# A change to a kernel

A Trainium2 kernel in raw Bass. Each change is traced through the code before it is run; then its result is given, and at the end why.

## The inputs

From the reference program:

~~~python
D_MODEL = 1024
BATCH = 1
SEQ = 1024
DEPTH = 1
DEC_BATCH = 8
DEC_SEQ = 1
PAST_LEN = 2048
PAGE_SIZE = 128
HEAD_DIM = 64
NSA_HEADS = 8
NSA_GROUPS = 2
HPG = NSA_HEADS // NSA_GROUPS
ROT_DIM = HEAD_DIM // 4
ROPE_THETA = 500000.0
CMP_BLK = 32
CMP_STRIDE = 16
CMP_HID = HEAD_DIM
SLC_BLK = 64
N_SEL = 16
WINDOW = 512
Q_BLK = 128
HG_HEADS = 4
HG_FDIM = 128
HG_IDIM = 128
HG_CHUNK = 64
D_FF = 2816
CONV_W = 3
EPS = 1e-6
NEG = -1e30
NSA_WIDTH = NSA_HEADS * HEAD_DIM
KV_WIDTH = NSA_GROUPS * HEAD_DIM
HG_FWIDTH = HG_HEADS * HG_FDIM
HG_IWIDTH = HG_HEADS * HG_IDIM
IN_SPLITS = (NSA_WIDTH, KV_WIDTH, KV_WIDTH, KV_WIDTH, KV_WIDTH, KV_WIDTH, KV_WIDTH, 3 * NSA_HEADS,
             HG_FWIDTH, HG_FWIDTH, HG_IWIDTH, HG_IWIDTH, D_MODEL, D_MODEL)
N_IN = sum(IN_SPLITS)
kernel_name = 'nsa_hgrn2_gated_hybrid_step'
~~~

The reference program's inputs, by name, type and shape:

~~~text
x_prompt: float32 [1, 1024, 1024]
x_sample: float32 [8, 1, 1024]
cache_cmp_k: float32 [1, 160, 128, 2, 64]
cache_cmp_v: float32 [1, 160, 128, 2, 64]
cache_slc_k: float32 [1, 160, 128, 2, 64]
cache_slc_v: float32 [1, 160, 128, 2, 64]
cache_win_k: float32 [1, 8, 512, 2, 64]
cache_win_v: float32 [1, 8, 512, 2, 64]
state_hgrn: float32 [1, 8, 4, 128, 128]
state_ffn_conv: float32 [1, 8, 2, 2816]
page_table: int32 [8, 16]
c_prompt: float32 [1, 1024]
c_sample: float32 [8, 1024]
ada_w: float32 [1, 1024, 6144]
ada_b: float32 [1, 6144]
norm_attn: float32 [1, 1024]
norm_ffn: float32 [1, 1024]
w_in: float32 [1, 1024, 5400]
q_gain: float32 [1, 64]
k_gain: float32 [1, 3, 64]
cmp_w1: float32 [1, 2, 2048, 64]
cmp_w2: float32 [1, 2, 64, 64]
cmp_pe: float32 [1, 2, 32, 64]
hg_lb: float32 [2, 512]
hg_norm: float32 [1, 128]
w_br_nsa: float32 [1, 512, 1024]
w_br_hg: float32 [1, 512, 1024]
w_out: float32 [1, 1024, 1024]
w_up: float32 [1, 1024, 5632]
conv_w: float32 [1, 3, 2816]
conv_b: float32 [1, 2816]
w_down: float32 [1, 2816, 1024]
~~~

## The kernel

This version passes the check below. Parts that the changes do not touch are left out, as marked.

~~~python
import math
import numpy as np
import concourse.bass as bass
import concourse.mybir as mybir
F32 = mybir.dt.float32
F32R = mybir.dt.float32r
BF16 = mybir.dt.bfloat16
I32 = mybir.dt.int32
U32 = mybir.dt.uint32
U8 = mybir.dt.uint8
ALU = mybir.AluOpType
ACT = mybir.ActivationFunctionType
AX = mybir.AxisListType
P = 128
D = 1024
KT = D // P
SEQ = 1024
NB = 8
TOK = SEQ + NB
TT = SEQ // P
CH = TOK // 3
HD = 64
NH = 8
NG = 2
HPG = NH // NG
CMP_STRIDE = 16
NSUB_P = SEQ // CMP_STRIDE
NC_P = NSUB_P - 1
# ... lines 29 to 36 left out
NS_S = PAST // SLC + 1
WIN = 512
HGH = 4
DFF = 2816
FT = DFF // P
EPS = 1e-6
X3 = 4128
# ... lines 44 to 48 left out
class Core:
    pass
class Unit:
    def __init__(self, kind, t, h, lo, n, last):
        self.kind, self.t, self.h, self.lo, self.n, self.last = kind, t, h, lo, n, last
# ... lines 54 to 57 left out
        self.sem, self.base, self.n, self.per = sem, 0, 0, None
    def link(self, eng, ins):
        self.n += 1
        ins.then_inc(self.sem, 1)
        eng.wait_ge(self.sem, self.base + self.n)
    def enter(self, i, per):
        self.before = self.base + self.n
# ... lines 65 to 71 left out
    add = np.zeros((P, 2, P), np.float32)
# ... lines 73 to 106 left out
def allocate(nc):
# ... lines 108 to 122 left out
    s.ring, s.ring_short = region("ring", 8192)
    s.work, s.work_short = region("work", 25904)
    s.ident = sb("ident", [P, P], F32)
    s.identb = sb("identb", [P, P], BF16)
    s.ones = sb("ones", [P, P], F32)
    s.add = sb("add", [P, 2, P], BF16)
# ... lines 129 to 138 left out
    s.psall = nc.alloc_psum_tensor("psall", [P, 8 * 512], F32)
    s.ps = [s.psall[:, 512 * i:512 * (i + 1)] for i in range(8)]
    s.stage_sems = []
    def sem(name):
        s.stage_sems.append(nc.alloc_semaphore(name))
        return s.stage_sems[-1]
    s.sem = sem
# ... lines 146 to 148 left out
    s.oN = view(s.work, 0, 4, TOK)
    s.oH = view(s.work, 4128, 4, TOK)
    s.qT = view(s.work, 8256, 4, TOK)
    s.ksT = view(s.work, 12384, TOK)
    s.kwT = view(s.work, 13416, TOK)
    s.vkv = view(s.work, 14448, TT + 1, 2, P)
    s.vhi = view(s.work, 16752, TT + 1, 512)
    s.gates = view(s.work, 21360, TT + 1, 24)
    s.kcT = view(s.work, 21576, NB + 1, P)
    s.vc = view(s.work, 22728, NB + 1, P)
    return s
def wait(eng, sem, value):
    if not isinstance(value, int) or value > 0:
        eng.wait_ge(sem, value)
def recycle(nc, s):
    nc.clear_and_free_semaphores(s.stage_sems)
    nc.all_engine_barrier()
    s.stage_sems.clear()
def view(t, start, *shape):
    n = 1
    for x in shape:
        n *= x
# ... lines 171 to 177 stand in the diff
def high(eng, hi, src):
    return eng.tensor_copy(hi, src)
def low(eng, lo, src, hi):
    return eng.tensor_tensor(lo, src, hi, ALU.subtract)
def product(pe, out, w, x, first, last):
    pe.matmul(out, w[0], x[0], start=first, stop=False)
    pe.matmul(out, w[0], x[1], start=False, stop=False)
    return pe.matmul(out, w[1], x[0], start=False, stop=last)
class Norm:
    def __init__(self, s, name, A, shift, t, lo, sq, logs, rstd, part, banks):
        self.s, self.A, self.shift, self.t, self.lo = s, A, shift, t, lo
        self.sq, self.logs, self.rstd, self.part, self.banks = sq, logs, rstd, part, banks
        self.squared, self.summed, self.rstd_ready = (s.sem(f"{name}_{x}") for x in ("squared", "summed", "rstd"))
        self.scaled, self.hi_ready, self.ready = (s.sem(f"{name}_{x}") for x in ("scaled", "hi", "ready"))
    def square(self, act, k):
        wait(act, self.summed, k - 1)
        act.activation(self.sq[k % 2], self.s.xT[:, k, :], ACT.Square).then_inc(self.squared, 1)
    def sum(self, pe, k):
        pe.wait_ge(self.squared, k + 1)
        for c in range(3):
            last = pe.matmul(self.s.ps[self.banks[c]][:, 0:CH], self.s.ones[:, :], self.sq[k % 2][:, c * CH:(c + 1) * CH],
                             start=(k == 0), stop=(k == KT - 1))
        last.then_inc(self.summed, 1)
    def root(self, act):
        s = self.s
        act.wait_ge(self.summed, KT)
        for c in range(3):
            last = act.activation(self.logs[:, c * CH:(c + 1) * CH], s.ps[self.banks[c]][:, 0:CH], ACT.Ln,
                                  bias=s.eps[:, 0:1], scale=1.0 / D)
        s.act_chain.link(act, last)
        act.activation(self.rstd, self.logs, ACT.Exp, scale=-0.5).then_inc(self.rstd_ready, 1)
        act.wait_ge(self.rstd_ready, 1)
    def take_high(self, act):
        s = self.s
        for k in range(KT):
            act.wait_ge(self.scaled, k + 1)
            act.activation(s.hT[:, k, 0:SEQ], self.t[:, k, 0:SEQ], ACT.Identity,
                           bias=s.mod[:, self.shift + k, 0:1]).then_inc(self.hi_ready, 1)
    def scale_and_take_low(self, v):
        s, ch, t = self.s, self.s.dve_chain, self.t
        dec = slice(SEQ, TOK)
        part = self.part
        ch.link(v, v.tensor_tensor(part, s.xT[:, :, dec], self.A[:, :, 1:NB + 1], ALU.mult))
# ... lines 221 to 224 left out
        def take_low(k):
            v.wait_ge(self.hi_ready, k + 1)
            v.scalar_tensor_tensor(out=self.lo[:, k, 0:SEQ], in0=t[:, k, 0:SEQ], scalar=s.mod[:, self.shift + k, 0:1],
                                   in1=s.hT[:, k, 0:SEQ], op0=ALU.add, op1=ALU.subtract).then_inc(self.ready, 1)
# ... lines 229 to 234 left out
def stage_modulation(nc, s, T, norm, projections):
    x_tm = view(s.work, 0, TT + 1, D)
    rows = view(s.work, 9216, P)
# ... lines 238 to 250 left out
    with nc.Block() as block:
        @block.sync
        def _(sp):
            sp.dma_start(s.ident[:, :], T["c_ident"]).then_inc(c_in, 16)
            sp.dma_start(c_tm[0:1, :], T["c_prompt"]).then_inc(c_in, 16)
            sp.dma_start(c_tm[1:NB + 1, :], T["c_sample"]).then_inc(c_in, 16)
            for n in range(PANELS):
                wait(sp, panel_used, n - 3)
# ... lines 259 to 267 left out
        def _(act):
            act.dma_start(rows[0:48, :], T["ada_b"][0].rearrange("(r p) -> r p", p=P)).then_inc(x_in, 16)
            act.dma_start(rows[48:56, :], T["norm_attn"][0].rearrange("(r p) -> r p", p=P)).then_inc(x_in, 16)
            act.dma_start(rows[56:64, :], T["norm_ffn"][0].rearrange("(r p) -> r p", p=P)).then_inc(x_in, 16)
            act.dma_start(rows[64:72, :], T["hg_lb"].rearrange("a (r p) -> (a r) p", p=P)).then_inc(x_in, 16)
            act.dma_start(rows[72:73, :], T["hg_norm"]).then_inc(x_in, 16)
# ... lines 274 to 282 left out
            for g in range(1, NGRP, 2):
                t, half = g // 2, g % 2
# ... lines 285 to 295 left out
        def _(pe):
# ... lines 297 to 314 left out
            for g in range(NGRP):
                t, half = g // 2, g % 2
# ... lines 317 to 338 left out
        def _(v):
# ... lines 340 to 353 left out
            for g in range(0, NGRP, 2):
                t, half = g // 2, g % 2
# ... lines 356 to 368 left out
    ch = s.dve_chain
# ... lines 370 to 375 left out
        self.raw = [view(home[g % 2], 4096, KT, w) for g, (_, w) in enumerate(self.groups)]
        self.hi, self.lo = ([short[g % 2](at, KT, w) for g, (_, w) in enumerate(self.groups)] for at in (0, 4096))
# ... lines 378 to 389 left out
def stage_token_major(nc, s, T, weights, norm):
    groups, raw, w_hi, w_lo, w_loaded = weights.groups, weights.raw, weights.hi, weights.lo, weights.loaded
# ... lines 392 to 403 left out
    normed, turned, turn_read = s.sem("t_normed"), s.sem("t_turned"), s.sem("t_turn_read")
# ... lines 405 to 407 left out
    with nc.Block() as block:
# ... lines 409 to 448 left out
            def turn(u):
                g, t = u // NT, u % NT
                if u < 0 or g > 2:
                    return
                n = rows_of(t)
                pe.wait_ge(normed, u + 1)
                if u >= 2:
                    pe.wait_ge(turn_read, u - 1)
                out = s.ps[6 + u % 2]
                if g == 0:
                    for j in range(HPG):
                        last = pe.transpose(out[:, j * P:j * P + n], qn[u % 3][0:n, j * P:(j + 1) * P],
                                            s.ident[0:n, 0:n])
                else:
                    at = 256 if g == 1 else 0
                    last = pe.transpose(out[:, 0:n], qn[u % 3][0:n, at:at + P], s.ident[0:n, 0:n])
                last.then_inc(turned, 1)
# ... lines 466 to 543 left out
        def _(v):
# ... lines 545 to 551 left out
            for u in range(3 * NT):
# ... lines 553 to 558 left out
                if g == 0:
                    kinds, heads, gain, out = NG, HPG, 0, qn[u % 3]
                elif g == 1:
                    kinds, heads, gain, out = 2, NG, 1, qn[u % 3]
                else:
                    kinds, heads, gain, out = 1, NG, 3, qn[u % 3]
# ... lines 565 to 572 left out
                shape = (n, kinds, heads, HD)
# ... lines 574 to 601 left out
def stage_compress(nc, s, T):
    rows = [view(s.ring, 2048 * a, CMP_STRIDE, P) for a in range(2)]
    pairs = [view(s.ring, 4096 + 2048 * a, NG, 8, P) for a in range(2)]
# ... lines 605 to 618 left out
    turned, mixed, made = s.sem("c_turned"), s.sem("c_mixed"), s.sem("c_made")
# ... lines 620 to 644 left out
    with nc.Block() as block:
        @block.sync
        def _(sp):
# ... lines 648 to 657 left out
            for a, src in enumerate((T["p_ck"], T["p_cv"])):
                sp.dma_start(rows[a][0:NSUB_P].rearrange("p t c -> p (t c)"),
                             src[0, 0].rearrange("(n t) g d -> n (t g d)", t=CMP_STRIDE)).then_inc(prompt_in[a], 16)
        @block.gpsimd
        def _(pool):
            pool.wait_ge(idx_ready, 1)
            for b in range(NB):
                for a, src in enumerate((T["cache_cmp_k"], T["cache_cmp_v"])):
                    pool.wait_ge(turned, 4 * (2 * b + a) + 4)
# ... lines 667 to 671 left out
        def _(pe):
            pe.wait_ge(small, 160)
            pe.transpose(s.ps[6][:, 0:32], pe_rows[0:32, :], s.ident[0:32, 0:32]).then_inc(pe_terms, 1)
# ... lines 675 to 682 left out
            def turn(q, a, n):
                pe.wait_ge(*((prompt_in[a], 16) if isinstance(q, int) and q == 0 else (rows_in[a], 16 * q)))
                for bank in range(4):
                    wait(pe, evac_a if bank % 2 else evac_v, 2 * (2 * q + a - 1) + bank // 2 + 1)
                    for j in range(4):
                        last = pe.transpose(s.ps[bank][:, j * P:j * P + n], rows[a][0:n, 4 * bank + j, :],
                                            s.ident[0:n, 0:n])
                    last.then_inc(turned, 1)
            def mix(q, a, n):
                pe.wait_ge(evac_a, 2 * (2 * q + a) + 2)
                pe.wait_ge(evac_v, 2 * (2 * q + a) + 2)
                wait(pe, summed, 2 * q + a - 1)
# ... lines 695 to 698 left out
            def make(q, a, n):
                m = n - 1
                pe.wait_ge(gelu, 2 * q + a + 1)
                wait(pe, placed, 2 * q + a - 1)
# ... lines 703 to 711 left out
        def evacuate(eng, copy, done, banks):
            def run(q, a, n):
                wait(eng, mixed, 2 * q + a - 1)
                for bank in banks:
                    eng.wait_ge(turned, 4 * (2 * q + a) + bank + 1)
                    src = view(s.ps[bank], 0, 2, 2, P)
# ... lines 718 to 724 left out
        def _(act):
            act.wait_ge(pe_terms, 1)
            def lift_gelu(q, a, n):
                m = n - 1
                act.wait_ge(mixed, 2 * q + a + 1)
                wait(act, summed, 2 * q + a - 1)
                src = view(s.ps[4 + a], 0, NG, P)
                act.activation(lifted[a][0:HD, :, 0:m], src[HD:P, :, 1:n], ACT.Identity,
                               bias=pe_h[0:HD, a:a + 1]).then_inc(lift, 1)
                act.wait_ge(summed, 2 * q + a + 1)
                wait(act, made, 2 * q + a - 1)
                act.activation(act_h[a][0:HD, :, 0:m], hid[a][0:HD, :, 0:m], ACT.Gelu_apprx_tanh).then_inc(gelu, 1)
            act.wait_ge(pe_read, 2)
            pipeline(act, evacuate(act, lambda o, i: act.activation(o, i, ACT.Copy), evac_a, (1, 3)), lift_gelu, nothing)
        @block.vector
        def _(v):
# ... lines 741 to 746 left out
            v.tensor_copy(view(s.work, X3 + 256, 32), s.ps[6][:, 0:32]).then_inc(pe_read, 1)
            v.wait_ge(pe_terms, 2)
            v.tensor_copy(pe_h[0:HD, :], s.ps[7][0:HD, 0:2]).then_inc(pe_read, 1)
            def add(q, a, n):
                m = n - 1
                v.wait_ge(lift, 2 * q + a + 1)
                wait(v, gelu, 2 * q + a - 1)
                src = view(s.ps[4 + a], 0, NG, P)
                v.tensor_tensor(hid[a][0:HD, :, 0:m], src[0:HD, :, 0:m], lifted[a][0:HD, :, 0:m],
                                ALU.add).then_inc(summed, 1)
            def place(q, a, n):
                m = n - 1
                v.wait_ge(made, 2 * q + a + 1)
                if a == 0:
                    keys = s.kcT.rearrange("p q n -> p (q n)")
                    for g in range(NG):
                        half = slice(g * HD, (g + 1) * HD)
                        last = v.tensor_copy(keys[half, bass.ds(q * P, m)], s.ps[6][half, g * P:g * P + m])
                else:
                    values = s.vc.rearrange("p q n -> p (q n)")
                    last = v.tensor_copy(values[0:m, bass.ds(q * P, P)], s.ps[7][0:m, 0:P])
# ... lines 768 to 822 stand in the diff
            sp.dma_start(cmp_add_f, T["c_cmp_add"]).then_inc(masks_in, 16)
# ... lines 824 to 999 stand in the diff
    buf = [view(s.ring, 2048 * i, 16, P) for i in range(BUFS)]
    of = [(b + 2) % BUFS for b in range(NB)]
    win_keys = [view(s.ring, 512 * b, 4, P) for b in range(NB)]
    win_vals = [view(s.ring, 4096 + 512 * b, 4, P) for b in range(NB)]
    keysT = [view(s.work, 8256 + 2048 * i, 16, P) for i in range(2)]
    win_keysT = [view(s.work, 8256 + 512 * b, 4, P) for b in range(NB)]
    scT = view(s.work, 12384, 16, ROWS)
    prT = view(s.work, 13408, 16, ROWS)
    win_scT, win_prT = view(s.work, 15544, 4, ROWS), view(s.work, 15800, 4, ROWS)
    rows = view(s.work, X3, 2048)[0:ROWS]
    Y = X3 + 2048
    qbd = view(s.work, Y, ROWS)
    knew = view(s.work, Y + 64, 2, NB)
    gate = view(s.work, Y + 80, 3)[0:ROWS]
    own = view(s.work, Y + 88, NB)[0:ROWS]
    over = view(s.work, Y + 96, NS_S)
# ... lines 1016 to 1020 left out
    grp = view(s.work, Y + 448, NB * NG)
# ... lines 1022 to 1031 left out
    turned, evac_v, evac_a = s.sem("d_turned"), s.sem("d_evac_v"), s.sem("d_evac_a")
# ... lines 1033 to 1036 left out
    o_rows = view(s.work, X3, NB, P)[0:NH]
    O = s.psall[0:NH, 6 * 512:8 * 512].rearrange("p (b c) -> p b c", c=P)
    with nc.Block() as block:
        @block.sync
        def _(sp):
            for b in range(NB):
                sp.dma_start(win_keys[b], T["cache_win_k"][0, b].rearrange("(p t) g d -> p t (g d)", t=4)).then_inc(wk_in, 16)
            sp.dma_start(gate, T["gate_rows"].rearrange("b (h c) -> (b h) c", c=3)).then_inc(small, 16)
# ... lines 1045 to 1051 left out
        def _(pool):
            def gather(src, b):
                pool.indirect_dma_start(
                    out=buf[of[b]].rearrange("p t c -> p (t c)"), out_offset=None,
                    in_=src[0].rearrange("n (j t) g d -> (n j) (t g d)", t=CMP_STRIDE),
                    in_offset=bass.IndirectOffsetOnAxis(ap=s.gidx[:, b:b + 1], axis=0)).then_inc(buf_in[of[b]], 16)
            for b in range(NB):
                if b >= 2:
                    pool.wait_ge(turned, 4 * (b - 1))
                gather(T["cache_slc_k"], b)
            for b in range(NB):
                if b < BUFS:
                    pool.wait_ge(turned, NB + 4 * (b + BUFS + 1))
# ... lines 1065 to 1068 left out
        def _(pe):
# ... lines 1070 to 1076 left out
            def turn_keys(src, chunks, first):
                for c in range(chunks):
                    for k in range(4):
                        last = pe.transpose(s.ps[(first + c) % 4][:, k * P:(k + 1) * P], src[:, 4 * c + k, :], s.ident[:, :])
                    last.then_inc(turned, 1)
# ... lines 1082 to 1120 left out
            steps = (compressed_rows, compressed_weights, importance, window_rows, window_weights)
# ... lines 1122 to 1155 left out
            head = lambda w, b: w[:, b * NH:(b + 1) * NH]
# ... lines 1157 to 1187 left out
        def _(act):
            ch = s.act_chain
            exps = [0]
# ... lines 1191 to 1197 left out
            copy = lambda o, i: act.activation(o, i, ACT.Copy)
# ... lines 1199 to 1324 left out
    raw = [view(s.ring, 2048 * i + 1024, KT, P) for i in range(2)]
# ... lines 1326 to 1331 left out
    X = [view(s.work, 21360 + 1024 * i, SEQ) for i in range(2)]
    AT = view(s.work, 23408, TT, P)
    kdT = view(s.work, 24432, TT, P)
    o_tm = view(s.work, 21360 + 1024, TT, P)
    masks = view(s.work, 25456, 256).bitcast(U8).rearrange("p (l n) -> p l n", l=8)
    st = view(s.work, 25712, 192)
    lb, om, e2, most = (st[:, 4 * i:4 * i + 4] for i in (0, 1, 2, 4))
    dec, dec_d, ssq, rstd, lnv = (st[:, 24 + 8 * i:32 + 8 * i] for i in range(5))
    od, sqd, lnd, rstd_d, part = (st[:, 64 + 8 * i:72 + 8 * i] for i in range(5))
# ... lines 1341 to 1345 left out
    diff, exped, x_ready = s.sem("g_diff"), s.sem("g_exped"), s.sem("g_x_ready")
# ... lines 1347 to 1637 left out
        self.raw = [view(t, at + 2048, 2, KT, P) for t, at in ((s.ring, 0), (s.work, 16512))]
        self.hi, self.lo = ([short(at + o, 2, KT, P) for short, at in ((s.ring_short, 0), (s.work_short, 16512))]
                            for o in (0, 2048))
# ... lines 1641 to 1643 left out
        for branch, c in enumerate((C_GA, C_GB)):
# ... lines 1645 to 1649 left out
    raw, w_hi, w_lo, loaded = gate_weights.raw, gate_weights.hi, gate_weights.lo, gate_weights.loaded
# ... lines 1651 to 1653 left out
    part = view(s.work, 23696, TOK)
# ... lines 1655 to 1769 left out
    raw = [view(s.ring, 2048 * i + 1024, KT, P) for i in range(2)]
    w_hi, w_lo = ([s.ring_short(2048 * i + at, KT, P) for i in range(2)] for at in (0, 1024))
    part = view(s.ring, 4096, NB)
# ... lines 1773 to 1859 left out
        self.raw = [view(s.ring, 4096 * f + 2048, 2, KT, P) for f in range(2)]
        self.split = [[s.ring_short(4096 * f + 2048 * i, 2, KT, P) for i in range(2)] for f in range(2)]
        self.rows = view(s.work, 19208, DFF)
# ... lines 1863 to 1866 left out
        for part in range(2):
# ... lines 1868 to 1875 left out
    hi, lo = s.hT, s.work_short(0, KT, TOK)
# ... lines 1877 to 1883 left out
    rows = up_weights.rows
# ... lines 1885 to 1892 left out
    buf_out, turned, copied, out = s.sem("f_buf_out"), s.sem("f_turned"), s.sem("f_copied"), s.sem("f_out")
# ... lines 1894 to 1896 left out
    def groups(eng, body, per=None, ch=None):
# ... lines 1898 to 2127 left out
    turned, done = s.sem("o_turned"), [s.sem("o_done_v"), s.sem("o_done_a")]
# ... lines 2129 to 2203 left out
    for name, shape in _OUTS:
# ... lines 2205 to 2215 left out
~~~

## The check

Each version is built for the chip and then run in the instruction-level simulator with its race detector on. The run must end, and the outputs must be finite and agree with the reference within bounds. A version can fail by a data race, a semaphore race, a deadlock, NaN or inf, wrong values, a read of memory that it has not written, or a refusal by the build. The simulator fills memory that was never written with NaN and refuses most reads of bytes that still belong to an earlier tile.

## Change 1, to the kernel above

~~~diff
--- before.py
+++ after.py
@@ -171,7 +171,7 @@
     v = t[:, start:start + n]
     if len(shape) == 1:
         return v
-    names = "abcd"[:len(shape)]
+    names = "abcdef"[:len(shape)]
     return v.rearrange(f"p ({' '.join(names)}) -> p {' '.join(names)}", **dict(zip(names, shape)))
 def bc(ap, shape):
     return ap.to_broadcast(list(shape))
@@ -768,55 +768,89 @@
                 last.then_inc(placed, 1)
             pipeline(v, evacuate(v, v.tensor_copy, evac_v, (0, 2)), add, place)
 def stage_prompt_attention(nc, s, T):
-    prob = [view(s.ring, 1024 * i, 1024) for i in range(2)]
-    probT = [view(s.ring, 2048 + 1024 * i, 1024) for i in range(2)]
-    o_tm = [view(s.ring, 4096 + 512 * i, 512) for i in range(2)]
-    part = view(s.ring, 5120, 512)
-    top = view(s.ring, 5632, 2, 8)
-    total = view(s.ring, 5648, 4, 8)
-    coef = view(s.ring, 5680, 8)
+    PROB = 6656
+    prob = view(s.ring, 0, PROB)
+    cmp_prob = view(s.ring, PROB, NH, HD)
+    kx = [s.ring_short(PROB + 512, SEQ), s.work_short(24136, SEQ)]
+    ka = [s.work_short(12384, SEQ), s.work_short(13416, SEQ)]
+    k_raw = [s.ksT, s.kwT]
+    split_T = [[s.work_short(1024 * i + 512 * part, 512) for part in range(2)] for i in range(3)]
+    cmp_mul = view(s.work, 3072, TT, HD)
+    o_low = view(s.work, 3584, 512)
+    HALF = TT // 2
+    values = [s.work_short(at, HALF, 2, NG, 2, HD) for at in (X3, 14448)]
+    v_late = view(s.work, 0, HALF, 2, P)
+    q_split = [[s.work_short(6176 + 1024 * i + 512 * part, HPG, P) for part in range(2)] for i in range(2)]
     cmp_add = view(s.work, 23880, 256).bitcast(BF16).rearrange("p (t n) -> p t n", t=TT)
-    cmp_add_f = view(s.ring, 6144, TT, HD)
-    cmp_mul = view(s.ring, 6656, TT, HD)
+    cmp_add_f = view(s.ring, 0, TT, HD)
+    vc_short = s.work_short(25160, NG, 2, HD)
+    top = view(s.work, 25416, 4)
+    total = view(s.work, 25420, 4, HPG)
+    recip = view(s.work, 25436, 4, HPG)
+    cmp_top = view(s.work, 25452, NH)
+    cmp_total = view(s.work, 25460, NH)
+    k_rounded = s.ring_short(2048, 2, SEQ)
     score = [s.psall[:, 1024 * i:1024 * (i + 1)] for i in range(2)]
     turn_ps = [s.ps[4], s.ps[5]]
     out_ps = [s.ps[6], s.ps[7]]
     masks_in, mask_cast, window_out = s.sem("a_masks"), s.sem("a_mask_cast"), s.sem("a_window_out")
-    scored, maxed, exped, masked = s.sem("a_scored"), s.sem("a_maxed"), s.sem("a_exped"), s.sem("a_masked")
-    turned, pv, combined = s.sem("a_turned"), s.sem("a_pv"), s.sem("a_combined")
-    moved = [s.sem("a_moved_v"), s.sem("a_moved_a")]
-    units = []
+    v_high, v_low, v_copied, k_round, k_low_x, k_low_a, k_high = (
+        s.sem(f"a_{n}") for n in ("v_high", "v_low", "v_copied", "k_round", "k_low_x", "k_low_a", "k_high"))
+    vc_high, vc_split = s.sem("a_vc_high"), s.sem("a_vc_split")
+    q_high_p, q_high_a, q_low_p, q_low_v = (s.sem(f"a_{n}") for n in ("q_high_p", "q_high_a", "q_low_p", "q_low_v"))
+    scored, maxed, exped, inverted, normed = (s.sem(f"a_{n}") for n in ("scored", "maxed", "exped", "inverted", "normed"))
+    cmp_masked, cmp_inverted, cmp_normed = s.sem("a_cmp_masked"), s.sem("a_cmp_inverted"), s.sem("a_cmp_normed")
+    turned, high_done, low_done, pv = s.sem("a_turned"), s.sem("a_high"), s.sem("a_low"), s.sem("a_pv")
+    o_half, o_done, o_moved = s.sem("a_o_half"), s.sem("a_o_done"), s.sem("a_o_moved")
+    units, tiles, items = [], [], []
+    at = 0
     for t in range(TT):
-        units.append(Unit(kind=0, t=t, h=0, lo=0, n=TT // 2, last=True))
-        for kind in (1, 2):
-            for h in range(NH):
-                lo = 0 if kind == 1 else max(0, t - WIN // P)
-                units.append(Unit(kind=kind, t=t, h=h, lo=lo, n=t + 1 - lo, last=h == NH - 1))
-        if t:
-            units.insert(len(units) - 8, Unit(kind=3, t=t - 1, h=0, lo=0, n=4, last=False))
-    units.append(Unit(kind=3, t=TT - 1, h=0, lo=0, n=4, last=False))
-    chunk = real = 0
-    for u in units:
-        u.chunks = []
-        width = 8 if u.kind == 0 else u.n
-        for c0 in range(0, width, 4):
-            u.chunks.append((chunk, c0, min(4, width - c0)))
-            chunk += 1
-        u.branch = 3 * u.t + u.kind
-        if u.kind < 3:
-            u.i = real
-            real += 1
-    scored_units = [u for u in units if u.kind < 3]
-    def done_chunks(c):
-        return c // 2 + 1
-    def steps():
-        ahead = 2
-        for u in units:
-            nxt = None
-            if u.kind < 3:
-                nxt = scored_units[ahead] if ahead < len(scored_units) else None
-                ahead += 1
-            yield u, nxt
+        for g in range(NG):
+            for kind in (1, 2):
+                u = Core()
+                u.t, u.g, u.kind, u.pair = t, g, kind, 2 * t + g
+                u.lo = 0 if kind == 1 else max(0, t - WIN // P)
+                u.n = t + 1 - u.lo
+                u.index, u.first = len(units), len(tiles)
+                keys = ([None] if kind == 2 else []) + list(range(u.lo, t + 1))
+                for c in keys:
+                    tiles.append((u, c))
+                u.last = len(tiles) - 1
+                size = HPG * u.n * P
+                at = 0 if at + size > PROB else at
+                u.at, u.end = at, at + size
+                at += size
+                u.freed = max([w.last + 1 for w in units if w.at < u.end and u.at < w.end], default=0)
+                u.items = ([("cmp", u, 0)] if kind == 2 and g == 0 else []) + [("head", u, j) for j in range(HPG)]
+                items += u.items
+                units.append(u)
+    number = {(kind, u.index, j): i for i, (kind, u, j) in enumerate(items)}
+    pair_items = [max(number[x[0], x[1].index, x[2]] for u in units if u.pair == p for x in u.items) for p in range(2 * TT)]
+    pair_first = [min(u.first for u in units if u.pair == p) for p in range(2 * TT)]
+    pair_last = [max(u.last for u in units if u.pair == p) for p in range(2 * TT)]
+    heads_before = [sum(k == "head" for k, _, _ in items[:i]) for i in range(len(items) + 1)]
+    plan = []
+    AHEAD = 7
+    nxt = q_next = 0
+    def issue():
+        nonlocal nxt, q_next
+        kind, u, j = items[nxt]
+        while q_next < 2 * TT and q_next <= u.pair + 1 and (q_next < 2 or pair_items[q_next - 2] < nxt):
+            plan.append(("queries", q_next))
+            q_next += 1
+        plan.append(("score", nxt))
+        nxt += 1
+    for i, (u, c) in enumerate(tiles):
+        while nxt < len(items) and items[nxt][1].index <= u.index:
+            issue()
+        for _ in range(2):
+            if nxt < len(items) and items[nxt][1].first <= i + AHEAD and items[nxt][1].freed <= i:
+                issue()
+        plan.append(("tile", i))
+    def place(u):
+        return 512 - P * ((u.n + 1) // 2) if u.n > 4 else 0
+    def probability(u, j):
+        return prob[:, u.at + j * u.n * P:u.at + (j + 1) * u.n * P]
     with nc.Block() as block:
         @block.sync
         def _(sp):
@@ -824,176 +858,293 @@
             sp.dma_start(cmp_mul, T["c_cmp_mul"]).then_inc(masks_in, 16)
         @block.gpsimd
         def _(pool):
+            for kind in range(2):
+                pool.tensor_copy(kx[kind][HD:P, :], k_raw[kind][HD:P, 0:SEQ]).then_inc(k_round, 1)
+                pool.tensor_copy(k_rounded[0:HD, kind, :], k_raw[kind][0:HD, 0:SEQ]).then_inc(k_round, 1)
+            def queries(p):
+                g, cols, buf = p % 2, slice(p // 2 * P, (p // 2 + 1) * P), q_split[p % 2]
+                half = slice(g * HD, (g + 1) * HD)
+                if p >= 2:
+                    pool.wait_ge(scored, pair_items[p - 2] + 1)
+                pool.tensor_copy(buf[0][half], s.qT[half, :, cols]).then_inc(q_high_p, 1)
+                pool.wait_ge(q_high_p, p + 1)
+                pool.tensor_tensor(buf[1][half], s.qT[half, :, cols], buf[0][half], ALU.subtract).then_inc(q_low_p, 1)
+                pool.wait_ge(q_low_p, p + 1)
+            def normalise(i):
+                kind, u, j = items[i]
+                if kind == "cmp":
+                    pool.wait_ge(exped, i + 1)
+                    pool.tensor_tensor(cmp_prob, cmp_prob, bc(cmp_mul[:, u.t, :].unsqueeze(1), (P, NH, HD)),
+                                       ALU.mult).then_inc(cmp_masked, 1)
+                    pool.wait_ge(cmp_inverted, u.t + 1)
+                    pool.tensor_tensor(cmp_prob, cmp_prob, bc(cmp_total.unsqueeze(2), (P, NH, HD)),
+                                       ALU.mult).then_inc(cmp_normed, 1)
+                    return
+                column = (u.g * HPG + j) * 3 + u.kind
+                pool.wait_ge(inverted, heads_before[i] + 1)
+                p = probability(u, j)
+                pool.tensor_scalar(p, p, recip[:, u.index % 4, j:j + 1], s.gates[:, u.t, column:column + 1],
+                                   ALU.mult, ALU.mult).then_inc(normed, 1)
+            queries(0)
+            queries(1)
+            pool.wait_ge(k_round, 4)
+            for part, raw in enumerate((s.vkv[:, 0:HALF], v_late)):
+                pool.wait_ge(v_high, part + 1)
+                heads = raw.rearrange("p c k (g d) -> p (c k) g d", g=NG)
+                packed = values[part].rearrange("p c k g x d -> p (c k) g x d")
+                pool.tensor_tensor(packed[:, :, :, 0, :], heads, packed[:, :, :, 1, :], ALU.subtract).then_inc(v_low, 1)
             for new, old in ((T["s_wk"], T["cache_win_k"]), (T["s_wv"], T["cache_win_v"])):
                 pool.dma_start(new[0, :, 0:WIN - 1].rearrange("b t g d -> b (t g d)"),
                                old[0, :, 1:WIN].rearrange("b t g d -> b (t g d)")).then_inc(window_out, 16)
+            heads = cmps = 0
+            for what, i in plan:
+                if what == "queries" and i >= 2:
+                    pool.wait_ge(v_low, 2)
+                    wait(pool, normed, heads)
+                    wait(pool, cmp_normed, cmps)
+                    queries(i)
+                elif what == "score":
+                    normalise(i)
+                    heads += items[i][0] == "head"
+                    cmps += items[i][0] == "cmp"
+            pool.wait_ge(o_done, 2 * TT)
+            pool.tensor_copy(s.oN[:, 3, 0:SEQ], s.qT[:, 3, 0:SEQ]).then_inc(o_moved, 1)
+            pool.wait_ge(o_moved, 1)
             pool.wait_ge(window_out, 32)
         @block.tensor
         def _(pe):
-            def scores(u):
-                wait(pe, exped, u.i - 1)
-                ps = score[u.i % 2]
-                if u.kind == 0:
+            def scores(i):
+                kind, u, j = items[i]
+                wait(pe, exped, i - 1)
+                ps, cols = score[i % 2], slice(u.t * P, (u.t + 1) * P)
+                if kind == "cmp":
                     for g in range(NG):
                         pe.matmul(ps[:, 512 * g:512 * g + 256], s.identb[:, :],
                                   bc(cmp_add[:, u.t, :].unsqueeze(1), (P, HPG, HD)), start=True, stop=False)
+                    for h in range(HPG):
+                        for g in range(NG):
+                            last = pe.matmul(ps[:, 512 * g + h * HD:512 * g + h * HD + NC_P],
+                                             s.qT[g * HD:(g + 1) * HD, h, cols],
+                                             s.kcT[g * HD:(g + 1) * HD, 0, 0:NC_P], start=False, stop=(h == HPG - 1))
+                    last.then_inc(scored, 1)
+                    return
+                pe.wait_ge(q_low_p, u.pair + 1)
+                pe.wait_ge(q_low_v, u.pair + 1)
+                keys = (kx if u.g else ka)[u.kind - 1]
+                q_hi, q_lo = (part[:, j, :] for part in q_split[u.pair % 2])
+                begin = place(u)
+                for c0, c1 in ((0, u.n),) if u.n <= 4 else ((0, (u.n + 1) // 2), ((u.n + 1) // 2, u.n)):
+                    diag, far = c1 == u.n, u.kind == 2 and u.t >= WIN // P and c0 == 0
+                    out = ps[:, begin + c0 * P:begin + c1 * P]
+                    moving = keys[:, (u.lo + c0) * P:(u.lo + c1) * P]
+                    pe.matmul(out, q_hi, moving, start=True, stop=False)
+                    last = pe.matmul(out, q_lo, moving, start=False, stop=not (diag or far))
+                    if far:
+                        last = pe.matmul(ps[:, begin:begin + P], s.identb[:, :], s.add[:, 1, :], start=False, stop=not diag)
+                    if diag:
+                        last = pe.matmul(ps[:, begin + (u.n - 1) * P:begin + u.n * P], s.identb[:, :], s.add[:, 0, :],
+                                         start=False, stop=True)
+                last.then_inc(scored, 1)
+            def turn(i):
+                u, c = tiles[i]
+                if i == u.first:
+                    pe.wait_ge(normed, HPG * (u.index + 1))
+                wait(pe, low_done, i - 1)
+                if c is None:
+                    pe.wait_ge(cmp_normed, u.t + 1)
                     for j in range(HPG):
-                        for g in range(NG):
-                            last = pe.matmul(ps[:, 512 * g + j * HD:512 * g + j * HD + NC_P],
-                                             s.qT[g * HD:(g + 1) * HD, j, u.t * P:(u.t + 1) * P],
-                                             s.kcT[g * HD:(g + 1) * HD, 0, 0:NC_P], start=False,
-                                             stop=(j == HPG - 1))
+                        last = pe.transpose(turn_ps[i % 2][0:NC_P, j * P:(j + 1) * P],
+                                            cmp_prob[:, u.g * HPG + j, 0:NC_P], s.ident[:, :])
                 else:
-                    g, j = u.h // HPG, u.h % HPG
-                    keys = s.ksT if u.kind == 1 else s.kwT
-                    for c0 in range(0, u.n, 4):
-                        c1 = min(u.n, c0 + 4)
-                        diag = c1 == u.n
-                        far = u.kind == 2 and u.t >= WIN // P and c0 == 0
-                        last = pe.matmul(ps[:, c0 * P:c1 * P], s.qT[g * HD:(g + 1) * HD, j, u.t * P:(u.t + 1) * P],
-                                         keys[g * HD:(g + 1) * HD, (u.lo + c0) * P:(u.lo + c1) * P],
-                                         start=True, stop=not (diag or far))
-                        if far:
-                            last = pe.matmul(ps[:, 0:P], s.identb[:, :], s.add[:, 1, :], start=False, stop=not diag)
-                        if diag:
-                            last = pe.matmul(ps[:, (u.n - 1) * P:u.n * P], s.identb[:, :], s.add[:, 0, :],
-                                             start=False, stop=True)
-                last.then_inc(scored, 1)
+                    for j in range(HPG):
+                        last = pe.transpose(turn_ps[i % 2][:, j * P:(j + 1) * P],
+                                            probability(u, j)[:, (c - u.lo) * P:(c - u.lo + 1) * P], s.ident[:, :])
+                last.then_inc(turned, 1)
+            def weigh(i):
+                u, c = tiles[i]
+                pe.wait_ge(low_done, i + 1)
+                if i == pair_first[u.pair]:
+                    wait(pe, o_done, u.pair - 1)
+                rows = NC_P if c is None else P
+                if c is None:
+                    pe.wait_ge(vc_split, 1)
+                    kept = vc_short[0:NC_P, u.g].rearrange("p x d -> p (x d)")
+                else:
+                    pe.wait_ge(v_low, c // HALF + 1)
+                    kept = values[c // HALF][:, c % HALF, u.kind - 1, u.g].rearrange("p x d -> p (x d)")
+                for part in range(2):
+                    last = pe.matmul(out_ps[u.pair % 2], kept, split_T[i % 3][part][0:rows],
+                                     start=(i == pair_first[u.pair] and part == 0),
+                                     stop=(i == pair_last[u.pair] and part == 1))
+                last.then_inc(pv, 1)
             pe.wait_ge(mask_cast, 1)
-            scores(scored_units[0])
-            scores(scored_units[1])
-            for u, nxt in steps():
-                if u.kind == 3:
-                    pe.wait_ge(combined, 3 * u.t + 3)
-                elif u.kind == 0:
-                    pe.wait_ge(masked, u.t + 1)
-                else:
-                    pe.wait_ge(exped, u.i + 1)
-                for c, c0, n in u.chunks:
-                    wait(pe, moved[c % 2], done_chunks(c) - 1)
-                    out = turn_ps[c % 2]
-                    for k in range(n):
-                        if u.kind == 0:
-                            h = c0 + k
-                            last = pe.transpose(out[0:NC_P, k * P:(k + 1) * P], prob[u.i % 2][:, h * HD:h * HD + NC_P],
-                                                s.ident[:, :])
-                        else:
-                            src = o_tm[u.t % 2] if u.kind == 3 else prob[u.i % 2]
-                            last = pe.transpose(out[:, k * P:(k + 1) * P], src[:, (c0 + k) * P:(c0 + k + 1) * P],
-                                                s.ident[:, :])
-                    last.then_inc(turned, 1)
-                if nxt:
-                    scores(nxt)
-                if u.kind == 3:
-                    continue
-                for c, c0, n in u.chunks:
-                    pe.wait_ge(moved[c % 2], done_chunks(c))
-                out = out_ps[u.branch % 2]
-                if u.h == 0:
-                    wait(pe, combined, u.branch - 1)
-                if u.kind == 0:
-                    for h in range(NH):
-                        g = h // HPG
-                        last = pe.matmul(out[:, h * HD:(h + 1) * HD], probT[u.i % 2][0:NC_P, h * P:(h + 1) * P],
-                                         s.vc[0:NC_P, 0, g * HD:(g + 1) * HD], start=True, stop=True)
-                else:
-                    g = u.h // HPG
-                    for k in range(u.n):
-                        last = pe.matmul(out[:, u.h * HD:(u.h + 1) * HD], probT[u.i % 2][:, k * P:(k + 1) * P],
-                                         s.vkv[:, u.lo + k, u.kind - 1, g * HD:(g + 1) * HD],
-                                         start=(k == 0), stop=(k == u.n - 1))
-                last.then_inc(pv, 1)
-        def copy_chunks(eng, copy, which, u):
-            for c, c0, n in u.chunks:
-                if c % 2 != which:
-                    continue
-                eng.wait_ge(turned, c + 1)
-                if u.kind == 3:
-                    copy(s.oN[:, :, u.t * P:(u.t + 1) * P], view(turn_ps[which], 0, 4, P)).then_inc(moved[which], 1)
-                    continue
-                wait(eng, pv, u.i - 1)
-                rows = NC_P if u.kind == 0 else P
-                copy(probT[u.i % 2][0:rows, c0 * P:(c0 + n) * P],
-                     turn_ps[which][0:rows, 0:n * P]).then_inc(moved[which], 1)
+            pe.wait_ge(k_high, 2)
+            for what, i in plan:
+                if what == "score":
+                    scores(i)
+                elif what == "tile":
+                    turn(i)
+                    if i >= 2:
+                        weigh(i - 2)
+            weigh(len(tiles) - 2)
+            weigh(len(tiles) - 1)
         @block.scalar
         def _(act):
-            def exps(u):
-                act.wait_ge(maxed, u.i + 1)
-                if u.kind == 0:
-                    act.activation(prob[u.i % 2][:, 0:512], prob[u.i % 2][:, 0:512], ACT.Exp).then_inc(exped, 1)
-                else:
-                    before = [w for w in scored_units if w.i == u.i - 2]
-                    if before:
-                        act.wait_ge(turned, before[0].chunks[-1][0] + 1)
-                    act.activation(prob[u.i % 2][:, 0:u.n * P], score[u.i % 2][:, 0:u.n * P], ACT.Exp,
-                                   bias=top[:, u.i % 2, 0:1],
-                                   accum_out=total[:, u.branch % 4, u.h:u.h + 1]).then_inc(exped, 1)
-            exps(scored_units[0])
-            exps(scored_units[1])
-            for u, nxt in steps():
-                copy_chunks(act, lambda o, i: act.activation(o, i, ACT.Copy), 1, u)
-                if nxt:
-                    exps(nxt)
+            def queries(p):
+                g, cols, buf = p % 2, slice(p // 2 * P, (p // 2 + 1) * P), q_split[p % 2]
+                half, other = slice(g * HD, (g + 1) * HD), slice((1 - g) * HD, (2 - g) * HD)
+                if p >= 2:
+                    act.wait_ge(scored, pair_items[p - 2] + 1)
+                act.activation(buf[0][other], s.qT[half, :, cols], ACT.Copy).then_inc(q_high_a, 1)
+            def exponent(i):
+                kind, u, j = items[i]
+                act.wait_ge(maxed, i + 1)
+                if kind == "cmp":
+                    flat = cmp_prob.rearrange("p h n -> p (h n)")
+                    act.activation(flat, flat, ACT.Exp).then_inc(exped, 1)
+                    return
+                wait(act, turned, u.freed)
+                if u.index >= 4:
+                    act.wait_ge(inverted, HPG * (u.index - 4) + j + 1)
+                begin = place(u)
+                act.activation(probability(u, j), score[i % 2][:, begin:begin + u.n * P], ACT.Exp, bias=top[:, i % 4:i % 4 + 1],
+                               accum_out=total[:, u.index % 4, j:j + 1]).then_inc(exped, 1)
+            def high_part(i):
+                u, c = tiles[i]
+                rows = NC_P if c is None else P
+                act.wait_ge(turned, i + 1)
+                wait(act, pv, i - 2)
+                act.activation(split_T[i % 3][0][0:rows], turn_ps[i % 2][0:rows, :], ACT.Copy).then_inc(high_done, 1)
+            def lower_half(p):
+                act.wait_ge(pv, pair_last[p] + 1)
+                wait(act, o_done, p)
+                act.activation(o_low[0:HD], out_ps[p % 2][HD:P, :], ACT.Copy).then_inc(o_half, 1)
+            queries(0)
+            queries(1)
+            act.activation(vc_short[0:NC_P, :, 1, :], s.vc[0:NC_P, 0, :].rearrange("p (g d) -> p g d", g=NG),
+                           ACT.Copy).then_inc(vc_high, 1)
+            for kind in range(2):
+                act.wait_ge(k_low_a, kind + 1)
+                act.activation(ka[kind][0:HD, :], k_rounded[0:HD, kind, :], ACT.Copy).then_inc(k_high, 1)
+            act.activation(v_late, s.vkv[:, HALF:TT], ACT.Copy).then_inc(v_copied, 1)
+            for part, raw in enumerate((s.vkv[:, 0:HALF], v_late)):
+                act.wait_ge(v_copied, 1)
+                wait(act, v_low, part)
+                heads = raw.rearrange("p c k (g d) -> p (c k) g d", g=NG)
+                packed = values[part].rearrange("p c k g x d -> p (c k) g x d")
+                act.activation(packed[:, :, :, 1, :], heads, ACT.Copy).then_inc(v_high, 1)
+            act.wait_ge(mask_cast, 1)
+            act.wait_ge(v_low, 2)
+            waiting = []
+            for what, i in plan:
+                if what == "queries" and i >= 2:
+                    queries(i)
+                elif what == "score":
+                    if len(waiting) == 2:
+                        exponent(waiting.pop(0))
+                    waiting.append(i)
+                elif what == "tile":
+                    while waiting and items[waiting[0]][1].index <= tiles[i][0].index:
+                        exponent(waiting.pop(0))
+                    high_part(i)
+                    while waiting:
+                        exponent(waiting.pop(0))
+                    if i >= 2 and i - 2 in pair_last:
+                        lower_half(pair_last.index(i - 2))
+            lower_half(2 * TT - 1)
+            act.wait_ge(o_done, 2 * TT)
+            act.activation(s.oN[:, 2, 0:SEQ], s.qT[:, 2, 0:SEQ], ACT.Copy).then_inc(o_moved, 1)
+            act.wait_ge(o_moved, 1)
         @block.vector
         def _(v):
             ch = s.dve_chain
-            def maxima(u):
-                v.wait_ge(scored, u.i + 1)
-                ps, pr = score[u.i % 2], prob[u.i % 2]
-                wait(v, exped, u.i - 1)
-                if u.kind:
-                    v.tensor_reduce(top[:, u.i % 2, 0:1], ps[:, 0:u.n * P], AX.X, ALU.max,
+            def queries(p):
+                g, cols, buf = p % 2, slice(p // 2 * P, (p // 2 + 1) * P), q_split[p % 2]
+                half, other = slice(g * HD, (g + 1) * HD), slice((1 - g) * HD, (2 - g) * HD)
+                v.wait_ge(q_high_p, p + 1)
+                if p >= 2:
+                    v.wait_ge(scored, pair_items[p - 2] + 1)
+                v.tensor_tensor(buf[1][other], s.qT[half, :, cols], buf[0][half], ALU.subtract).then_inc(q_low_v, 1)
+            def maximum(i):
+                kind, u, j = items[i]
+                v.wait_ge(scored, i + 1)
+                wait(v, exped, i - 3)
+                if kind == "head":
+                    begin = place(u)
+                    v.tensor_reduce(top[:, i % 4:i % 4 + 1], score[i % 2][:, begin:begin + u.n * P], AX.X, ALU.max,
                                     negate=True).then_inc(maxed, 1)
                     return
-                before = [w for w in scored_units if w.i == u.i - 2]
-                if before:
-                    v.wait_ge(turned, before[0].chunks[-1][0] + 1)
-                by_group = lambda x: x.rearrange("p (g j n) -> p g j n", g=NG, n=HD)
-                heads = ps.rearrange("p (g j n) -> p g j n", g=NG, n=HD)[:, :, 0:HPG]
-                most = top[:, u.i % 2, :].rearrange("p (g j) -> p g j", g=NG)
+                if u.t:
+                    old = units[u.index - 2]
+                    v.wait_ge(turned, old.first + 1)
+                heads = score[i % 2].rearrange("p (g j n) -> p g j n", g=NG, n=HD)[:, :, 0:HPG]
+                most = cmp_top.rearrange("p (g j) -> p g j", g=NG)
                 ch.link(v, v.tensor_reduce(most, heads, AX.X, ALU.max))
-                v.tensor_tensor(by_group(pr[:, 0:512]), heads, bc(most.unsqueeze(3), (P, NG, HPG, HD)),
-                                ALU.subtract).then_inc(maxed, 1)
-                v.wait_ge(exped, u.i + 1)
-                e = pr[:, 0:512].rearrange("p (h n) -> p h n", h=NH)
-                ch.link(v, v.tensor_tensor(e, e, bc(cmp_mul[:, u.t, :].unsqueeze(1), (P, NH, HD)), ALU.mult))
-                ch.link(v, v.tensor_reduce(total[:, u.branch % 4, :], e, AX.X, ALU.add))
-                v.tensor_scalar(total[:, u.branch % 4, :], total[:, u.branch % 4, :], 1e-30, None,
-                                ALU.max).then_inc(masked, 1)
-            def combine(u):
-                v.wait_ge(pv, u.i + 1)
-                ch.link(v, v.reciprocal(coef, total[:, u.branch % 4, :]))
-                gate = s.gates[:, u.t, :].rearrange("p (h c) -> p h c", c=3)[:, :, u.kind]
-                ch.link(v, v.tensor_tensor(coef, coef, gate, ALU.mult))
-                src = out_ps[u.branch % 2].rearrange("p (g j d) -> p g j d", g=NG, d=HD)
-                pairs = lambda x: x.rearrange("p (j g d) -> p g j d", g=NG, d=HD)
-                by = bc(coef.rearrange("p (g j) -> p g j", g=NG).unsqueeze(3), (P, NG, HPG, HD))
-                if u.kind == 0:
-                    if u.t >= 2:
-                        old = [w for w in units if w.kind == 3 and w.t == u.t - 2][0]
-                        v.wait_ge(turned, old.chunks[-1][0] + 1)
-                    v.tensor_tensor(pairs(o_tm[u.t % 2]), src, by, ALU.mult).then_inc(combined, 1)
-                else:
-                    v.wait_ge(combined, u.branch)
-                    ch.link(v, v.tensor_tensor(pairs(part), src, by, ALU.mult))
-                    v.tensor_tensor(o_tm[u.t % 2], o_tm[u.t % 2], part, ALU.add).then_inc(combined, 1)
+                v.tensor_tensor(cmp_prob.rearrange("p (g j) n -> p g j n", g=NG), heads,
+                                bc(most.unsqueeze(3), (P, NG, HPG, HD)), ALU.subtract).then_inc(maxed, 1)
+            def invert(i):
+                kind, u, j = items[i]
+                if kind == "head":
+                    v.wait_ge(exped, i + 1)
+                    if u.index >= 4:
+                        v.wait_ge(normed, HPG * (u.index - 4) + j + 1)
+                    v.reciprocal(recip[:, u.index % 4, j:j + 1], total[:, u.index % 4, j:j + 1]).then_inc(inverted, 1)
+                    return
+                v.wait_ge(cmp_masked, u.t + 1)
+                wait(v, cmp_normed, u.t)
+                gate = s.gates[:, u.t, :].rearrange("p (h c) -> p h c", c=3)[:, :, 0]
+                ch.link(v, v.tensor_reduce(cmp_total, cmp_prob, AX.X, ALU.add))
+                ch.link(v, v.tensor_scalar(cmp_total, cmp_total, 1e-30, None, ALU.max))
+                ch.link(v, v.reciprocal(cmp_total, cmp_total))
+                v.tensor_tensor(cmp_total, cmp_total, gate, ALU.mult).then_inc(cmp_inverted, 1)
+            def low_part(i):
+                u, c = tiles[i]
+                rows = NC_P if c is None else P
+                v.wait_ge(high_done, i + 1)
+                hi, lo = (x[0:rows] for x in split_T[i % 3])
+                v.tensor_tensor(lo, turn_ps[i % 2][0:rows, :], hi, ALU.subtract).then_inc(low_done, 1)
+            def gather(p):
+                g, cols = p % 2, slice(p // 2 * P, (p // 2 + 1) * P)
+                v.wait_ge(o_half, p + 1)
+                v.tensor_tensor(s.qT[g * HD:(g + 1) * HD, :, cols], view(out_ps[p % 2], 0, HPG, P)[0:HD],
+                                o_low[0:HD].rearrange("p (j n) -> p j n", j=HPG), ALU.add).then_inc(o_done, 1)
+            for kind in range(2):
+                v.wait_ge(k_round, 2 * kind + 1)
+                v.tensor_tensor(kx[kind][0:HD, :], k_raw[kind][HD:P, 0:SEQ], kx[kind][HD:P, :],
+                                ALU.subtract).then_inc(k_low_x, 1)
+                v.wait_ge(k_round, 2 * kind + 2)
+                v.wait_ge(k_low_x, kind + 1)
+                v.tensor_tensor(ka[kind][HD:P, :], k_raw[kind][0:HD, 0:SEQ], k_rounded[0:HD, kind, :],
+                                ALU.subtract).then_inc(k_low_a, 1)
+            queries(0)
+            queries(1)
             v.wait_ge(masks_in, 32)
             v.tensor_copy(cmp_add, cmp_add_f).then_inc(mask_cast, 1)
-            maxima(scored_units[0])
-            maxima(scored_units[1])
-            pending = None
-            for u, nxt in steps():
-                copy_chunks(v, v.tensor_copy, 0, u)
-                if nxt:
-                    maxima(nxt)
-                if pending:
-                    combine(pending)
-                    pending = None
-                if u.last:
-                    pending = u
-                    if u.kind == 2 and u.t == TT - 1:
-                        combine(u)
-                        pending = None
+            v.wait_ge(vc_high, 1)
+            v.tensor_tensor(vc_short[0:NC_P, :, 0, :], s.vc[0:NC_P, 0, :].rearrange("p (g d) -> p g d", g=NG),
+                            vc_short[0:NC_P, :, 1, :], ALU.subtract).then_inc(vc_split, 1)
+            waiting = []
+            for what, i in plan:
+                if what == "queries" and i >= 2:
+                    queries(i)
+                elif what == "score":
+                    maximum(i)
+                    waiting.append(i)
+                elif what == "tile":
+                    mine = [w for w in waiting if items[w][1].index <= tiles[i][0].index]
+                    waiting = [w for w in waiting if w not in mine]
+                    for w in mine:
+                        invert(w)
+                    low_part(i)
+                    for w in waiting:
+                        invert(w)
+                    waiting = []
+                    if i >= 2 and i - 2 in pair_last:
+                        gather(pair_last.index(i - 2))
+            gather(2 * TT - 1)
+            v.wait_ge(o_done, 2 * TT)
+            v.tensor_copy(s.oN[:, 0:2, 0:SEQ], s.qT[:, 0:2, 0:SEQ]).then_inc(o_moved, 1)
+            v.wait_ge(o_moved, 1)
 def stage_decode_attention(nc, s, T):
     ROWS = NB * NH
     BUFS = 4
~~~

### Trace

1. Hunks in order.
- `view`: names become "abcdef", so up to six free dimensions.
- Setup of `stage_prompt_attention`: new ring and work layout (prob 0..6656, cmp_prob, kx, ka, k_rounded, split_T, values, q_split, small columns), new semaphores, and lists `units`, `tiles`, `items`, `plan`.
- Sync: the DMA of cmp_add_f now lands at ring 0, and cmp_mul at work 3072.
- GpSimd: key rounding, query split, value low parts, normalisation, one third of the final copy to oN.
- Tensor: high/low score matmuls in PSUM banks 0-3, transposes in banks 4/5, weighting in banks 6/7.
- Scalar: half of the query high part, exps, high parts, o_low.
- Vector: query low part, maxima, reciprocals, low parts, gather into qT, part of the copy to oN.

2. `view`. `values` uses five names (HALF, 2, NG, 2, HD). The old string "abcd" would be too short and the new one suffices. Closed.

3. Do the regions overlap? Ring words: prob 0..6656, cmp_prob 6656..7168, kx[0] 7168..8192, which is the end of the 8192-word region. Work words: split_T 0..3072, cmp_mul 3072..3584, o_low 3584..4096, values[0] 4128..6176, q_split 6176..8224, and qT starts at 8256. values[1] covers 14448..16496, and the decode rows of vkv start at 16496. kx[1] covers 24136..25160, vc_short ends at 25416, and cmp_total ends at 25468, below 25904. The short views hold one element per word, as `w_hi, w_lo` spaced by 1024 for KT*P = 1024 elements show. k_rounded (ring 2048..4096) shares bytes with prob. Its last read is the copy by Scalar before `k_high`, and PE does `pe.wait_ge(k_high, 2)` before any score. cmp_add_f at ring 0 is read before `mask_cast`, which Scalar waits for before any exp. v_late shares 0..1024 with split_T, and Scalar waits `v_low` 2 before any high part. Closed.

4. In-place keys. Vector writes `ka[kind][HD:P]` over raw group 1 after `k_low_x` and `k_round` 2·kind+2, so both readers of those rows are done. Scalar writes `ka[kind][0:HD]` after `k_low_a`. The two SBUF inputs of each subtraction start on the same partition (64 and 64, or 0 and 0), so the mixed-quadrant hazard does not arise. Closed.

5. Who waits for `q_high_a`? Nobody. PE reads `q_split[..][0]` on the half Scalar wrote, waiting only on `q_low_p` and `q_low_v`. For pairs 0 and 1, `k_high` is incremented later by the same Scalar queue, which the Trainium skill's page on PSUM calls strict FIFO. For p ≥ 2, queries(p) stands in the plan before the first item of pair p-1. PE's first score i of pair p waits `exped` i-1, so exponent(i-2), an item of pair p-1 behind queries(p) on Scalar, is done. The order holds through that queue.

6. The score banks. With u.n = 5, begin = 512-384 = 128: three tiles fill 128..512 and two start at 512, so neither matmul crosses a bank. Each bank gets one start=True, and the mask matmuls follow with start=False. With n = 8, begin = 0 and the halves fill the banks exactly. Closed.

7. The plan by hand. Tiles: u0 has tile 0, u1 (kind 2, t=0, g=0) tiles 1 and 2, u2 tile 3, u3 tiles 4 and 5. Items: u0 is 0-3, u1 is cmp 4 and heads 5-8, u2 is 9-12. pair_items[0] = 8.
- i = 0: the while loop issues 0-3, with queries 0 and 1 before item 0 (q_next <= 1). The two-trip loop issues 4 and 5. Then tile 0.
- i = 1: the while loop issues 6, 7, 8 (u.index 1). Item 9 has first = 3 ≤ 8 and freed 0. Its pair is 1, so q_next = 2 meets 2 <= 2 and pair_items[0] = 8 < 9, and ("queries", 2) is appended. Then score 9, score 10, tile 1.
So the order is: tile 0, score 6, 7, 8, queries 2, score 9, 10, tile 1.

8. Vector over that stretch. At tile 0, `mine` = 0-3 are inverted, then low_part(0), then 4 and 5. `inverted` stands at 5 (heads 0-3 and 5). Scores 6, 7, 8 run `maximum` and only append to `waiting`. Queries 2 then calls `queries(2)`, whose first wait is `v.wait_ge(q_high_p, p + 1)`, that is 3. Items 6-8 are inverted only at tile 1, behind this wait.

9. GpSimd over the same stretch. `elif what == "score": normalise(i)` runs at once. normalise(6) does `pool.wait_ge(inverted, heads_before[i] + 1)`. The heads before item 6 are 0-3 and 5, so it waits for 6. The third increment of `q_high_p` is in `queries(2)`, behind normalise(6), 7 and 8 on this queue.

10. Could another engine break this? `inverted` is incremented only in Vector's `invert`, and `q_high_p` only in GpSimd's `queries`. Startup calls only queries(0) and queries(1), so `q_high_p` stops at 2. Vector waits for 3, GpSimd waits for `inverted` 6, and each holds the other's increment behind its wait. The cycle does not depend on timing.

11. Is the stretch before it reachable? PE's turn(0) needs `normed` 4, from normalise 0-3, which follow Vector's inversions of 0-3. invert(4) needs `cmp_masked` 1, which GpSimd gives after item 4's exp. Scalar at tile 0 flushes its waiting exps. Nothing here blocks, so the cycle of steps 8-9 is met.

12. Maxima of later compressed items wait `turned` for units[index-2]. For u5 the old unit is u3 with first tile 4, and item cmp(u5) is issued at i = 6. For u9 the old first is 13 and the issue is at i = 14. Those would close.

13. The tail. Three engines each increment `o_moved` once and each does `wait_ge(o_moved, 1)`. Any of three unordered increments can meet each wait, which is a semaphore race in form. It lies behind `o_done` 16.

14. Weighing. The certain fault on every schedule is the cycle between `q_high_p` 3 on Vector and `inverted` 6 on GpSimd, near the second tile. The `o_moved` ambiguity is ranked second, since the run never gets that far. The forecast is a hang.

Verdict before the run: it deadlocks (chance of passing: 3 in 100).

### Result

The version deadlocked.

~~~text
DeadlockException: Deadlock detected!
simulate(): machine quiescent with 18 timeline(s) still parked — deadlock:
  Core 0: PL waits for DVE, DVE waits for PL.
  The program has branches, so an instruction said to be still to come may never run.
  Core 0: PL is stuck at I-3462 (TensorScalarPtr, kernel.py:886): a_inverted (Sem178) is 5 and must be >= 6. DVE I-7352 (Reciprocal, kernel.py:1091) would add 1, but comes 6 instructions after I-7343, where DVE is stuck; 122 more instructions would add to it
~~~

## Trying a fix

Steps 8 to 10 found it: PL at I-3462 is `normalise(6)`, `a_inverted` 5 of 6; DVE at I-7343 is `queries(2)`, short of `q_high_p` 3. GpSimd must defer normalisations to the tile, as Vector does. Step 13's `o_moved` waits must count all three increments.

~~~diff
--- before.py
+++ after.py
@@ -898,4 +898,5 @@
                                old[0, :, 1:WIN].rearrange("b t g d -> b (t g d)")).then_inc(window_out, 16)
             heads = cmps = 0
+            waiting = []
             for what, i in plan:
                 if what == "queries" and i >= 2:
@@ -905,10 +906,14 @@
                     queries(i)
                 elif what == "score":
-                    normalise(i)
-                    heads += items[i][0] == "head"
-                    cmps += items[i][0] == "cmp"
+                    waiting.append(i)
+                elif what == "tile":
+                    for w in waiting:
+                        normalise(w)
+                        heads += items[w][0] == "head"
+                        cmps += items[w][0] == "cmp"
+                    waiting = []
             pool.wait_ge(o_done, 2 * TT)
             pool.tensor_copy(s.oN[:, 3, 0:SEQ], s.qT[:, 3, 0:SEQ]).then_inc(o_moved, 1)
-            pool.wait_ge(o_moved, 1)
+            pool.wait_ge(o_moved, 3)
             pool.wait_ge(window_out, 32)
         @block.tensor
@@ -1055,5 +1060,5 @@
             act.wait_ge(o_done, 2 * TT)
             act.activation(s.oN[:, 2, 0:SEQ], s.qT[:, 2, 0:SEQ], ACT.Copy).then_inc(o_moved, 1)
-            act.wait_ge(o_moved, 1)
+            act.wait_ge(o_moved, 3)
         @block.vector
         def _(v):
@@ -1145,5 +1150,5 @@
             v.wait_ge(o_done, 2 * TT)
             v.tensor_copy(s.oN[:, 0:2, 0:SEQ], s.qT[:, 0:2, 0:SEQ]).then_inc(o_moved, 1)
-            v.wait_ge(o_moved, 1)
+            v.wait_ge(o_moved, 3)
 def stage_decode_attention(nc, s, T):
     ROWS = NB * NH
~~~

GpSimd now reaches `queries(2)` before `normalise(6)`, and both engines treat items 6 to 8 at tile 1. Each wait then refers to an earlier or matching plan entry; units four apart always have a tile between them. Waiting for `o_moved` 3 leaves no uncounted increment. The `heads` and `cmps` counts follow issued normalisations. The remaining risk is a race or wrong value that the early deadlock hid. Chance of passing: 77 in 100.

The patched version passed the check.

The run confirms that no deadlock or race is reported and the values agree; it was not run on a chip. The patch cures the cycle, giving up GpSimd's normalising ahead of the tile. "GpSimd must defer normalisations" is too strong: Vector could instead invert its `waiting` items before `queries(i)` (by reading the plan, not run). The message does not describe I-7343; placing it in `queries(2)` is an inference. The `o_moved` edits were not tested alone.

## Why change 1 failed

The rule follows from the code and the message: two in-order instruction streams may not each wait for an increment that stands behind the other's wait. Before the change GpSimd had no work per score item, only the window DMAs and their wait; Vector and Scalar formed the totals, so no such pair of waits existed. A chip would hang too, since the cycle does not depend on timing (not run).

The trace in hindsight. The forecast of a hang was right. Steps 7 to 10 decided it, and they hold. One detail of step 1 is false: GpSimd copies `s.oN[:, 3, 0:SEQ]`, one quarter of the final copy and not one third (Scalar copies another quarter and Vector half). It has no bearing on the fault. Recounts agree on the issue of cmp(u5) at i = 6 and of cmp(u9) at i = 14; step 12 checked only those two. Step 3 rests on the left-out definitions of `ring_short` and `work_short`, inferred from spacing. The first run never reached step 13's shared `o_moved`. The patched version waits for all three increments, so its pass does not show whether the check would have refused the old waits. Its pass supports the layouts of step 3 and the unwaited `q_high_a` of step 5, which it keeps.

To carry over. When several engines walk one shared plan and one of them defers part of an entry's work to a later entry, check each entry that makes that engine wait for a partner: the partner must not need the deferred work before it can signal.
